# A change to a kernel

A Trainium2 kernel in raw Bass. Each change is traced through the code before it is run; then its result is given, and at the end why.

## The inputs

From the reference program:

~~~python
D_MODEL = 1024
BATCH = 1
SEQ = 512
DEPTH = 1
HEAD_DIM = 64
RWKV_WIDTH = D_MODEL // 2
RWKV_HEADS = RWKV_WIDTH // HEAD_DIM
ATTN_WIDTH = D_MODEL - RWKV_WIDTH
ATTN_HEADS = ATTN_WIDTH // HEAD_DIM
MIX_WIDTH = RWKV_WIDTH + ATTN_WIDTH
DECAY_RANK = 64
ICLR_RANK = 64
GATE_RANK = 128
RWKV_SPLITS = (RWKV_WIDTH, 2 * RWKV_WIDTH, 3 * RWKV_WIDTH, 3 * RWKV_WIDTH + DECAY_RANK, 3 * RWKV_WIDTH + DECAY_RANK + ICLR_RANK)
RWKV_COLS = 3 * RWKV_WIDTH + DECAY_RANK + ICLR_RANK + GATE_RANK
IN_COLS = RWKV_COLS + 3 * ATTN_WIDTH
DILATED_PATTERNS = ((128, 1), (512, 4), (2048, 16))
ROPE_THETA = 10000.0
PEER_HEADS = 8
PEER_N_KEYS = 128
PEER_N_EXPERTS = PEER_N_KEYS * PEER_N_KEYS
PEER_QUERY_DIM = 256
PEER_SUBKEY_DIM = PEER_QUERY_DIM // 2
PEER_TOPK = 16
PEER_TOKEN_BLOCK = 128
RMS_EPS = 1e-6
GN_EPS = 64e-5
kernel_name = 'hybrid_rwkv7_dilated_attn_peer'
_drawn_inputs = setup_inputs
def setup_inputs(seed: int = 0) -> dict:
    key = jax.random.key(seed)
    ks = jax.random.split(key, 22)
    L, D = DEPTH, D_MODEL
    f32 = jnp.float32
    def nrm(k, shape, scale):
        return jax.random.normal(k, shape, f32) * scale
    return {
        'x': nrm(ks[0], (BATCH, SEQ, D), 1.0),
        'norm_mix': 1.0 + nrm(ks[1], (L, D), 0.02),
        'w_in': nrm(ks[2], (L, D, IN_COLS), D ** -0.5),
        'rwkv_mu': jax.random.uniform(ks[3], (L, RWKV_COLS), f32),
        'rwkv_w0': jax.random.uniform(ks[4], (L, RWKV_WIDTH), f32, -6.0, -1.0),
        'rwkv_w_up': nrm(ks[5], (L, DECAY_RANK, RWKV_WIDTH), 0.1),
        'rwkv_a0': nrm(ks[6], (L, RWKV_WIDTH), 0.1),
        'rwkv_a_up': nrm(ks[7], (L, ICLR_RANK, RWKV_WIDTH), 0.5 * ICLR_RANK ** -0.5),
        'rwkv_g_up': nrm(ks[8], (L, GATE_RANK, RWKV_WIDTH), GATE_RANK ** -0.5),
        'rwkv_k_k': 0.85 + nrm(ks[9], (L, RWKV_WIDTH), 0.02),
        'rwkv_k_a': 1.0 + nrm(ks[10], (L, RWKV_WIDTH), 0.02),
        'rwkv_r_k': nrm(ks[11], (L, RWKV_HEADS, HEAD_DIM), 0.1),
        'rwkv_gn_w': 1.0 + nrm(ks[12], (L, RWKV_WIDTH), 0.02),
        'rwkv_gn_b': nrm(ks[13], (L, RWKV_WIDTH), 0.02),
        'w_out': nrm(ks[14], (L, MIX_WIDTH, D), MIX_WIDTH ** -0.5),
        'norm_ffn': 1.0 + nrm(ks[15], (L, D), 0.02),
        'peer_w_q': nrm(ks[16], (L, D, PEER_HEADS * PEER_QUERY_DIM), D ** -0.5),
        'peer_sub_keys': nrm(ks[17], (L, 2, PEER_N_KEYS, PEER_SUBKEY_DIM), PEER_SUBKEY_DIM ** -0.5),
        'peer_u': nrm(ks[18], (L, PEER_N_EXPERTS, D), D ** -0.5),
        'peer_v': nrm(ks[19], (L, PEER_N_EXPERTS, D), 0.5),
        'norm_final': 1.0 + nrm(ks[20], (D,), 0.02),
    }
def setup_inputs(seed=0):
    import zlib
    import numpy as np
    out = dict(_drawn_inputs(seed))
    spreads = {}
    factors = {}
    for name, (base, spread) in spreads.items():
        noise = np.random.default_rng([zlib.crc32(name.encode()), seed]).standard_normal(out[name].shape)
        drawn = base * np.exp(spread * noise) if base else spread * noise
        out[name] = jnp.asarray(drawn.astype(out[name].dtype))
    for name, factor in factors.items():
        out[name] = (out[name] * factor).astype(out[name].dtype)
    return out
~~~

## The kernel

This version passes the check below. Parts that the changes do not touch are left out, as marked.

~~~python
from contextlib import ExitStack
import concourse.bass as bass
import concourse.mybir as mybir
import numpy as np
F32 = mybir.dt.float32
F32R = mybir.dt.float32r
U32 = mybir.dt.uint32
ALU = mybir.AluOpType
ACT = mybir.ActivationFunctionType
AX = mybir.AxisListType.X
P = 128
D = 1024
T = 512
KT = D // P
TT = T // P
HD = 64
HP = 4
C = 64
NCH = T // C
NRW = 14
NQK = 8
NV = 4
NWIN = NRW + NQK + NV
PH = 8
TOPK = 16
NKEY = 128
NCAND = 64
RAW = 6
RQ = 4
SPL = 3
KAPPA = float(np.exp(-0.5))
RMS_EPS = 1e-6
GN_EPS = 64e-5
# ... lines 34 to 44 stand in the diff
    at = 0
    def put(name, a):
        nonlocal at
        a = np.asarray(a, np.float32)
        CONST_COLS[name] = (at, at + a.shape[1])
        at += a.shape[1]
        parts.append(a)
    r = np.arange(P)
    put("ident", np.eye(P))
# ... lines 54 to 63 left out
    put("iota", np.tile(np.arange(P), (P, 1)))
# ... lines 65 to 68 left out
    cols = []
    for delta in range(TT - 1, -1, -1):
# ... lines 71 to 74 left out
        cols.append(np.where(n > 0, np.log(np.maximum(n, 1)), -1e30))
    put("attn_bias", np.concatenate(cols, axis=1))
    put("keep", np.tile((np.arange(T) % C != 0), (P, 1)))
    s, t = r[:, None] % C, np.arange(C)[None, :]
    put("strict", s < t)
    put("inclusive", s <= t)
    for level in range(1, 6):
        m = 1 << level
        put(f"level{level}", (s // (2 * m) == t // (2 * m)) & (t // m < s // m))
# ... lines 84 to 89 stand in the diff
PARAM_COLS = {}
_at = 0
# ... lines 92 to 96 left out
class Steps:
    def __init__(self, eng, own, counts):
        self.eng, self.own, self.counts, self.last = eng, own, counts, None
    def do(self, ins, signal=None):
        sem = self.own if signal is None else signal
        ins.then_inc(sem, 1)
        self.counts[sem.name] = self.counts.get(sem.name, 0) + 1
        self.last = (sem, self.counts[sem.name])
    def settle(self):
        self.eng.wait_ge(*self.last)
# ... lines 107 to 113 left out
    S.cleared, S.stage = S.stage, []
def bc(ap, axis, n):
    ap = ap.unsqueeze(axis)
    shape = list(ap.shape)
    shape[axis] = n
    return ap.to_broadcast(shape)
# ... lines 120 to 128 left out
        last = nc.tensor.matmul(out[h], blocks[:, h], rhs, start=start, stop=stop)
    return last
def project(nc, S, dram):
    sem = S.sem
    with ExitStack() as ctx:
        def sb(name, shape, dt=F32):
            return ctx.enter_context(nc.sbuf_tensor(name, shape, dt))
# ... lines 136 to 150 left out
        s_raw = [sem(f"p_raw{i}") for i in range(RAW)]
        s_sq, s_ms, s_mean, s_rstd = sem("p_sq"), sem("p_ms"), sem("p_mean"), sem("p_rstd")
        s_xhi, s_xlo, s_col, s_colc = sem("p_xhi"), sem("p_xlo"), sem("p_col"), sem("p_colc")
        s_hi, s_lo, s_mm, s_out, s_zero = (sem("p_hi"), sem("p_lo"), sem("p_mm"), sem("p_out"),
                                                    sem("p_zero"))
        block = ctx.enter_context(nc.Block())
        @block.sync
        def _(sp):
            for n in range(NWIN):
                if n >= RAW:
                    sp.wait_ge(s_lo, n - RAW + 1)
                sp.dma_start(raw[:, n % RAW, :], dram["win_t"][n]).then_inc(s_raw[n % RAW], 16)
                if n == 0:
                    for q in range(4):
                        x = slice(2 * q, 2 * q + 2)
                        sp.dma_start(xt[:, x, :], dram["x_t"][:, x, :]).then_inc(s_x[q], 16)
                if n == 1:
                    sp.dma_start(S.consts[:, :], dram["consts"]).then_inc(s_const, 16)
                if n == 3:
                    sp.dma_start(S.up[:, :, :], dram["up"]).then_inc(s_rest, 16)
                    sp.dma_start(S.g_final[:, :], dram["g_final"]).then_inc(s_rest, 16)
        @block.gpsimd
        def _(pool):
            st = Steps(pool, S.own_pool, S.counts)
            st.do(pool.memset(zb[:, :, 0:1], 0.0), s_zero)
            st.do(pool.memset(S.q_padded[:, :, :], 0.0), s_zero)
        @block.scalar
        def _(act):
            st = Steps(act, S.own_act, S.counts)
            act.dma_start(S.params[:, :], dram["params"]).then_inc(s_param, 16)
            for n in range(NWIN):
                act.wait_ge(s_raw[n % RAW], 16 * (n // RAW + 1))
                if n >= SPL:
                    act.wait_ge(s_mm, n - SPL + 1)
                st.do(act.activation(w_hi[:, n % SPL, :], raw[:, n % RAW, :], ACT.Copy), s_hi)
# ... lines 186 to 197 left out
            act.wait_ge(s_mm, NWIN)
# ... lines 199 to 202 left out
        def _(dve):
# ... lines 204 to 211 left out
            def take(n):
# ... lines 213 to 217 left out
                if n == 0:
                    dve.wait_ge(s_zero, 1)
# ... lines 220 to 226 left out
            def rope(m):
# ... lines 228 to 234 left out
                if m == 0:
                    dve.wait_ge(s_zero, 2)
# ... lines 237 to 262 left out
        def _(pe):
            def swap(m):
                pe.wait_ge(s_out, NRW + m + 1)
# ... lines 266 to 269 left out
            for n in range(NWIN):
# ... lines 271 to 284 left out
                if n < NRW + NQK:
                    if n >= 3:
                        pe.wait_ge(s_out, n - 2)
# ... lines 288 to 304 left out
def attend(nc, S, dram):
    sem = S.sem
    with ExitStack() as ctx:
        def sb(name, shape, dt=F32):
            return ctx.enter_context(nc.sbuf_tensor(name, shape, dt))
# ... lines 310 to 314 left out
        den = sb("row_sum", [P, 32])
        rden = sb("row_inv", [P, 32])
# ... lines 317 to 323 stand in the diff
                h, t = divmod(u, TT)
                if u >= 3:
# ... lines 326 to 328 left out
            def turn(u):
# ... lines 330 to 336 left out
                last.then_inc(s_tr, 1)
# ... lines 338 to 357 left out
        def _(act):
            st = Steps(act, S.own_act, S.counts)
            def exps(u):
                t = u % TT
                act.wait_ge(s_neg, u + 1)
                st.do(act.activation(sm[:, u % R4, 0:(t + 1) * P], sm[:, u % R4, 0:(t + 1) * P], ACT.Exp,
                                     bias=nmx[:, u:u + 1], accum_out=den[:, u:u + 1]), s_exp)
            def take(u):
                h, t = divmod(u, TT)
                act.wait_ge(s_tr, u + 1)
# ... lines 368 to 385 left out
        def _(dve):
            st = Steps(dve, S.own_dve, S.counts)
            v = nc.vector
            for i in range(NU + 2):
                u, w = i, i - 2
                if u < NU:
                    t = u % TT
                    dve.wait_ge(s_sc, u + 1)
                    if u >= R4:
                        dve.wait_ge(s_tr, u - R4 + 1)
# ... lines 396 to 411 left out
def prepare(nc, S, dram):
    sem = S.sem
    with ExitStack() as ctx:
        def sb(name, shape, dt=F32):
            return ctx.enter_context(nc.sbuf_tensor(name, shape, dt))
# ... lines 417 to 425 left out
        R, K, V, WA, G = S.zm[:, 0:4, :], S.zm[:, 4:8, :], S.zm[:, 8:12, :], S.zm[:, 12, :], S.zm[:, 13, :]
# ... lines 427 to 431 left out
        block = ctx.enter_context(nc.Block())
        @block.tensor
        def _(pe):
# ... lines 435 to 465 left out
        def _(act):
# ... lines 467 to 486 left out
        def _(pool):
            st = Steps(pool, S.own_pool, S.counts)
            st.do(pool.tensor_scalar(omka[:, :], S.param_all("k_a"), -1.0, 1.0, ALU.mult, ALU.add), s_pd)
            pool.wait_ge(s_k, 1)
            st.do(pool.tensor_tensor(tmp[:, :, :], R, K, ALU.mult), s_rk)
        @block.vector
        def _(dve):
# ... lines 494 to 566 left out
def scan(nc, S, dram):
    sem = S.sem
    with ExitStack() as ctx:
        def sb(name, shape, dt=F32):
            return ctx.enter_context(nc.sbuf_tensor(name, shape, dt))
# ... lines 572 to 585 left out
        S.y_sq = S.zm[:, 8:10, :].rearrange("p a (g i) -> p (a g) i", i=HD)
# ... lines 587 to 590 left out
        s_zero, s_bd, s_bda, s_g, s_gev, s_tr, s_trev = (sem("s_zero"), sem("s_bd"), sem("s_bda"), sem("s_g"),
                                                         sem("s_gev"), sem("s_tr"), sem("s_trev"))
# ... lines 593 to 598 left out
        NL = 5
        par = [slice(0, C), slice(C, P)]
        block = ctx.enter_context(nc.Block())
# ... lines 602 to 606 left out
        def _(pool):
            st = Steps(pool, S.own_pool, S.counts)
            for buf in (bbd, kbd, lbd, rbtbd, aktbd, rktbd, abd, rbd):
                st.do(pool.memset(buf[:, :, :, :], 0.0), s_zero)
            st.do(pool.memset(st_s[:, 0, :, :], 0.0), s_zero)
            for ch in range(NCH):
                pool.wait_ge(s_tt0, 2 * (ch + 1))
                st.do(pool.tensor_tensor(ttbd[:, ch % HC], ttbd[:, ch % HC], bc(S.const("ident"), 1, HP), ALU.add),
                      s_eye)
            bonus = S.zm[:, 0:HP, :]
            st.do(pool.tensor_tensor(bonus, bonus, bc(S.param_all("gn_b"), 2, T), ALU.add))
        @block.tensor
        def _(pe):
            def products(ch):
# ... lines 621 to 625 left out
                for o, lhs in enumerate((aktbd[:, c], rktbd[:, c], ktbd[:, c % 2])):
                    for j in range(HP):
                        at = (o % 2) * HP * HD + j * HD
                        last = two_heads(nc, S.ps[:, 6 + o // 2, at:at + HD], lhs[:, j, :], S.v_chunk[:, ch, j, :])
                last.then_inc(s_pr, 1)
            for half in range(2):
# ... lines 632 to 635 left out
                for c in range(HC):
# ... lines 637 to 646 left out
                    last.then_inc(s_g, 1)
# ... lines 648 to 650 left out
                        nc.tensor.transpose(S.ps[:, 4, j * P:(j + 1) * P], bbd[:, c, j, :], S.const("ident"))
                    for j in range(HP):
                        last = nc.tensor.transpose(S.ps[:, 5, j * P:(j + 1) * P], kbd[:, c, j, :], S.const("ident"))
                    last.then_inc(s_tr, 1)
# ... lines 655 to 662 left out
                            last = nc.tensor.transpose(blocks(4 + c)[:, j, :], src[:, c, j, :], S.const("ident"))
# ... lines 664 to 720 left out
        def _(act):
            st = Steps(act, S.own_act, S.counts)
            for half in range(2):
                chunks = slice(half * HC, (half + 1) * HC)
                def take_products(ch):
                    act.wait_ge(s_pr, ch + 1)
                    c = ch % HC
                    for o in range(3):
                        at = (o % 2) * HP * HD
# ... lines 730 to 735 left out
                for c in range(HC):
                    ch = half * HC + c
                    act.wait_ge(s_tr, ch + 1)
# ... lines 739 to 745 left out
                act.wait_ge(s_zero, 9)
# ... lines 747 to 765 left out
        def _(dve):
            st = Steps(dve, S.own_dve, S.counts)
            v = nc.vector
            for half in range(2):
                if half:
                    dve.wait_ge(s_yo, HC)
                for i, (dst, src) in enumerate(((bbd, S.bs), (kbd, S.ks))):
                    if not half:
                        dve.wait_ge(s_zero, i + 1)
# ... lines 775 to 778 left out
                for c in range(HC):
                    ch = half * HC + c
                    dve.wait_ge(s_g, ch + 1)
                    g1 = S.ps[:, c % 2, :].rearrange("p (j w t) -> p j w t", j=HP, w=2)
                    g2 = S.ps[:, 2 + c % 2, :].rearrange("p (j w t) -> p j w t", j=HP, w=2)
                    for i, (dst, src, w, m) in enumerate(((lbd, g1, 0, "strict"), (rbtbd, g1, 1, "inclusive"),
                                                          (aktbd, g2, 0, "strict"), (rktbd, g2, 1, "inclusive"))):
                        if not ch:
                            dve.wait_ge(s_zero, 3 + i)
# ... lines 788 to 792 left out
                    dve.wait_ge(s_tr, ch + 1)
# ... lines 794 to 797 left out
                for level in range(NL):
# ... lines 799 to 804 left out
                    for c in range(HC):
                        dve.wait_ge(s_y, n + c + 1)
                        to = ttbd if level == NL - 1 else tbd
# ... lines 808 to 812 left out
                if not half:
                    dve.wait_ge(s_zero, 9)
# ... lines 815 to 839 left out
def normalise_heads(nc, S, dram):
    sem = S.sem
    s_tr = sem("n_tr")
    with nc.Block() as block:
# ... lines 844 to 849 left out
        def _(dve):
            st = Steps(dve, S.own_dve, S.counts)
            v = nc.vector
            for step in range(5):
                norm_step(S, dve, v, st, step, 1)
            for a in range(2):
                dve.wait_ge(s_tr, 2 + a + 1)
                for pp in range(2):
                    for h in range(2):
                        st.do(v.tensor_copy(*turned(1, a, pp, h)))
            st.settle()
            dve.wait_ge(S.y_taken, 8)
            for j in range(HP):
                st.do(v.scalar_tensor_tensor(M[:, j, :], M[:, j, :], S.param("gn_w", j), S.zm[:, j, :],
                                             ALU.mult, ALU.add))
            st.settle()
            st.do(v.tensor_tensor(M[:, 0:HP, :], M[:, 0:HP, :], S.gate[:, :, :], ALU.mult))
        @block.scalar
        def _(act):
            st = Steps(act, S.own_act, S.counts)
            for a in range(2):
                act.wait_ge(s_tr, a + 1)
                for pp in range(2):
                    for h in range(2):
                        to, src = turned(0, a, pp, h)
                        st.do(act.activation(to, src, ACT.Copy), S.y_taken)
                if a == 0:
                    act.wait_ge(S.y_var_ready, 2)
                    st.do(act.activation(S.y_var[:, 1, :], S.y_var[:, 1, :], ACT.Sqrt), S.y_std_ready)
        @block.tensor
        def _(pe):
            for q in range(2):
                pe.wait_ge(S.y_normed, q + 1)
                for a in range(2):
                    for c in range(4):
                        last = nc.tensor.transpose(
                            S.ps[:, 2 * a + q, c * P:(c + 1) * P],
                            S.y_chunk[:, 4 * q + c, 2 * a:2 * a + 2, :].rearrange("p j i -> p (j i)"),
                            S.const("ident"))
                    last.then_inc(s_tr, 1)
def mix(nc, S, dram):
    sem = S.sem
    with ExitStack() as ctx:
        def sb(name, shape, dt=F32):
            return ctx.enter_context(nc.sbuf_tensor(name, shape, dt))
# ... lines 895 to 906 left out
        s_ss, s_norm, s_sc, s_tr, s_thi, s_tlo = (sem("m_ss"), sem("m_norm"), sem("m_sc"),
                                                        sem("m_tr"), sem("m_thi"), sem("m_tlo"))
        block = ctx.enter_context(nc.Block())
        @block.sync
        def _(sp):
            for k in range(KT):
                if k >= 4:
                    sp.wait_ge(s_lo, k - 3)
                sp.dma_start(raw[:, k % 4, :], dram["wout"][k]).then_inc(s_raw[k % 4], 16)
                if k == 3:
                    sp.dma_start(S.h[:, :, :], dram["x"]).then_inc(s_x, 16)
                    sp.dma_start(S.xn_tok[:, :], dram["g_ffn_row"]).then_inc(s_grow, 16)
            for n in range(RQ):
                sp.dma_start(S.wq_raw[:, n, :], dram["wq_t"][n]).then_inc(S.wq_in[n], 16)
        @block.scalar
        def _(act):
            st = Steps(act, S.own_act, S.counts)
            for k in range(KT):
                st.do(act.activation(mx_hi[:, k, :], S.mixed[:, k, :], ACT.Copy), s_mhi)
                act.wait_ge(s_raw[k % 4], 16 * (k // 4 + 1))
                if k >= SPL:
                    act.wait_ge(s_mm, k - SPL + 1)
                st.do(act.activation(w_hi[:, k % SPL, :], raw[:, k % 4, :], ACT.Copy), s_hi)
            for t in range(TT):
                act.wait_ge(s_res, 2 * t + 2)
                if t:
                    st.settle()
                st.do(act.activation(sq[:, :], S.h[:, t, :], ACT.Square, accum_out=ss[:, t:t + 1]), s_ss)
            act.wait_ge(s_norm, 1)
            st.do(act.activation(ss[:, :], ss[:, :], ACT.Sqrt), s_norm)
            for k in range(KT):
                act.wait_ge(s_tr, k + 1)
                st.do(act.activation(S.xn_hi[:, k, :], S.ps[:, k, :], ACT.Copy, scale=S.param("g_ffn", k)), s_thi)
        @block.vector
        def _(dve):
# ... lines 942 to 971 left out
        def _(pe):
            for k in range(KT):
                pe.wait_ge(s_mlo, k + 1)
                pe.wait_ge(s_lo, k + 1)
                for o in range(8):
                    t, d = divmod(o, 2)
                    x, w = slice(t * P, (t + 1) * P), slice(d * T, (d + 1) * T)
                    last = three_pass(nc, S.ps[:, o, :], mx_hi[:, k, x], mx_lo[:, k, x], w_hi[:, k % SPL, w],
                                      w_lo[:, k % SPL, w], k == 0, k == KT - 1)
                    if k == KT - 1 or o == 7:
                        last.then_inc(s_mm, 1)
            pe.wait_ge(s_res, 8)
            pe.wait_ge(s_sc, TT)
            for k in range(KT):
                for t in range(TT):
                    last = nc.tensor.transpose(S.ps[:, k, t * P:(t + 1) * P], xs[:, t, k * P:(k + 1) * P],
                                               S.const("ident"))
                last.then_inc(s_tr, 1)
def route(nc, S, dram):
    sem = S.sem
    NQ = 2 * PH
    NW = NQ + NST
    NM = PH // 2
    TH = 2 * TT
    with ExitStack() as ctx:
        def sb(name, shape, dt=F32):
            return ctx.enter_context(nc.sbuf_tensor(name, shape, dt))
# ... lines 999 to 1012 left out
        posf = sb("pos_f", [P, 3, TH * TOPK])
        acc = sb("pos_acc", [P, 2, TH * TOPK])
        keyf = sb("key_table", [P, 2, TH, TOPK])
        delta = sb("row_steps", [P, TH, TOPK])
        wide = [sb(f"lookup{w}", [P, TH * TOPK, TOPK]) for w in range(2)]
        ex = sb("best_exp", [P, TT * PH, TOPK])
        small = sb("exp_sum", [P, TT * PH])
        tab = S.mixed[:, 0:3, :].rearrange("p w (t k) -> p w t k", k=PH * TOPK)
        s_k = sem("q_k")
# ... lines 1022 to 1029 stand in the diff
            sp.dma_start(keys[:, :, :], dram["keys_t"]).then_inc(s_k, 16)
            for n in range(NW):
                if n >= RQ:
                    sp.wait_ge(s_lo, n - RQ + 1)
                else:
                    continue
                src = dram["wq_t"][n] if n < NQ else dram["u_t"][:, n - NQ, :]
                sp.dma_start(raw[:, n % RQ, :], src).then_inc(s_raw[n % RQ], 16)
        @block.gpsimd
        def _(pool):
            st = Steps(pool, S.own_pool, S.counts)
            def weigh(m):
                for w in range(2):
                    pool.wait_ge(s_eq, 2 * m + w + 1)
                    x = wide[w][:, :, :].rearrange("p (h k) b -> p h k b", k=TOPK)
                    st.do(pool.tensor_tensor(x, x, bc((delta[:, :, :], keyf[:, 1, :, :])[w], 2, TOPK), ALU.mult),
                          s_mul)
            for n in range(NW):
                pool.wait_ge(s_hi, n + 1)
                st.do(pool.tensor_tensor(w_lo[:, n % SPL, :], raw[:, n % RQ, :], w_hi[:, n % SPL, :].bitcast(F32),
                                         ALU.subtract), s_lo)
                for m, after in enumerate((10, NQ - 1, NQ + 5)):
                    if n == after:
                        weigh(m)
        @block.scalar
        def _(act):
# ... lines 1056 to 1071 left out
            for n in range(NW + 1):
                if n < NW:
# ... lines 1074 to 1076 left out
                    st.do(act.activation(w_hi[:, n % SPL, :], raw[:, n % RQ, :], ACT.Copy), s_hi)
                if n == NW - 2:
                    act.wait_ge(s_sub, 1)
                    st.do(act.activation(ex[:, :, :], ex[:, :, :], ACT.Exp), s_e)
                if n > NQ:
                    take_hidden(n - 1)
                elif n >= 1:
# ... lines 1084 to 1092 stand in the diff
            def scores(h):
                pe.wait_ge(s_q, 2 * h + 2)
# ... lines 1095 to 1102 left out
            for n in range(NW):
# ... lines 1104 to 1106 left out
                tokens = T if n < NQ else TD
                for k in range(KT):
                    w = slice(k * P, (k + 1) * P)
                    last = three_pass(nc, S.ps[:, n % 3, 0:tokens], w_hi[:, n % SPL, w], w_lo[:, n % SPL, w],
                                      S.xn_hi[:, k, 0:tokens], S.xn_lo[:, k, 0:tokens], k == 0, k == KT - 1)
# ... lines 1112 to 1122 stand in the diff
            v = nc.vector
            both = [(t, c) for t in range(TT) for c in range(2)]
            def mark(m):
                pair = slice(2 * m, 2 * m + 2)
                st.do(v.tensor_copy(posf[:, 0, :].rearrange("p (t x) -> p t x", t=TT),
                                    pos[:, :, pair, :].rearrange("p t h k -> p t (h k)")))
                for i, low in enumerate((7, 3)):
# ... lines 1130 to 1158 left out
                st.do(v.tensor_tensor(wide[1][:, :, :], bc(S.const("iota")[:, 0:TOPK], 1, TH * TOPK),
                                      bc(acc[:, 0, :], 2, TOPK), ALU.is_equal), s_eq)
# ... lines 1161 to 1164 left out
            for h in range(PH):
# ... lines 1166 to 1197 left out
                if h % 2:
                    m = h // 2
                    if m:
                        for w in range(2):
                            dve.wait_ge(s_mul, 2 * m - 1 + w)
# ... lines 1203 to 1214 left out
            dve.wait_ge(s_e, 1)
            st.do(v.tensor_reduce(small[:, :], ex[:, :, :], AX, ALU.add))
# ... lines 1217 to 1219 left out
            st.do(v.tensor_tensor(tab[:, 2, :, :].rearrange("p t (h k) -> p (t h) k", h=PH), ex[:, :, :],
                                  bc(small[:, :], 2, TOPK), ALU.mult), s_keys)
            st.do(v.scalar_tensor_tensor(acc[:, 0, :], tab[:, 0, GT, :], float(NKEY), tab[:, 1, GT, :],
                                         ALU.mult, ALU.add))
# ... lines 1224 to 1321 stand in the diff
    GB = 3
    LAG = TOPK + 8
    BATCH = TOPK
    with ExitStack() as ctx:
        def sb(name, shape, dt=F32):
            return ctx.enter_context(nc.sbuf_tensor(name, shape, dt))
        u_raw = [*S.u_first, sb("u_raw", [P, D])[:, :]]
        v_raw = sb("v_raw", [P, VR, D])
        u_sel = sb("u_selected", [P, GB, D])
        products = sb("dot_products", [P, 2, D], mybir.dt.bfloat16)
        u_hi = sb("u_hi", [P, 2, D], F32R)
# ... lines 1333 to 1339 stand in the diff
        v_sel = sb("v_selected", [P, GB, D])
        h_sel = sb("hidden_selected", [P, NSEL])
        a_sel = sb("act_selected", [P, NSEL])
# ... lines 1343 to 1345 left out
        s_g = [sem(f"e_g{i}") for i in range(GR)]
        s_uhi, s_ulo, s_h, s_gelu, s_gated, s_ahi, s_alo = (sem("e_uhi"), sem("e_ulo"), sem("e_h"), sem("e_gelu"),
                                                            sem("e_gated"), sem("e_ahi"), sem("e_alo"))
        s_vhi, s_vlo, s_o, s_acc = sem("e_vhi"), sem("e_vlo"), sem("e_o"), sem("e_acc")
        s_ss, s_norm, s_sc, s_out = sem("e_ss"), sem("e_norm"), sem("e_sc"), sem("e_out")
        s_usel = [sem(f"e_usel{i}") for i in range(GB)]
        s_vsel = [sem(f"e_vsel{i}") for i in range(GB)]
        s_dot, s_act, s_mul, s_sum = sem("e_dot"), sem("e_act"), sem("e_mul"), sem("e_sum")
        block = ctx.enter_context(nc.Block())
        u_rows = dram["u_rows"]
        v_rows = dram["v"].rearrange("i j d -> (i j) d")
        def tile_of(n):
            return NST + n if n < NHID else n - NHID
# ... lines 1359 to 1363 left out
        def _(sp):
            def load_u(n):
                if n >= UR:
                    sp.wait_ge(s_ulo, n - UR + 1)
                if n >= 2:
                    sp.dma_start(u_raw[n % UR], dram["u_t"][:, tile_of(n), :]).then_inc(s_u[n % UR], 16)
            def load_v(n):
                if n >= VR:
                    sp.wait_ge(s_vlo, n - VR + 1)
                sp.dma_start(v_raw[:, n % VR, :], dram["v"][:, tile_of(n), :]).then_inc(s_v[n % VR], 16)
# ... lines 1374 to 1385 stand in the diff
                    load_u(n + 3)
                if n + 2 < NKEY:
                    load_v(n + 2)
            for t in (GT, *range(GT)):
                i = (t + 1) % TT
                sp.wait_ge(s_sc, i + 1)
                sp.dma_start(dram["out"][t * P:(t + 1) * P, :], S.h[:, t, :]).then_inc(s_out, 16)
            sp.wait_ge(s_out, 16 * TT)
        @block.gpsimd
        def _(pool):
            for i in range(NSEL + LAG):
                if i < NSEL:
                    if i >= GB:
                        pool.wait_ge(s_dot, i - GB + 1)
                    pool.indirect_dma_start(u_sel[:, i % GB, :], None, u_rows,
                                            bass.IndirectOffsetOnAxis(S.expert[:, i:i + 1], 0)).then_inc(
# ... lines 1402 to 1409 stand in the diff
                    pool.indirect_dma_start(v_sel[:, k % GB, :], None, v_rows,
                                            bass.IndirectOffsetOnAxis(S.expert[:, k:k + 1], 0)).then_inc(
                                                s_vsel[k % GB], 16)
        @block.scalar
        def _(act):
            def split_u(n):
# ... lines 1416 to 1418 left out
                act.activation(u_hi[:, n % 2, :], u_raw[n % UR], ACT.Copy).then_inc(s_uhi, 1)
            def selected(b):
                act.wait_ge(s_dot, BATCH * (b + 1))
                x = slice(b * BATCH, (b + 1) * BATCH)
                act.activation(a_sel[:, x], h_sel[:, x], ACT.Gelu).then_inc(s_act, 1)
            def square(t):
                act.activation(u_raw[2], S.h[:, t, :], ACT.Square, accum_out=ss[:, t:t + 1]).then_inc(s_ss, 1)
# ... lines 1426 to 1433 stand in the diff
                if n + 1 < NHID:
                    split_u(n + 1)
                if n < NHID:
# ... lines 1437 to 1439 left out
                    act.activation(act_g[:, n % 2, :], S.ps[:, n % 2, 0:TD], ACT.Gelu).then_inc(s_gelu, 1)
# ... lines 1441 to 1443 left out
                act.activation(v_hi[:, n % 2, :], v_raw[:, n % VR, :], ACT.Copy).then_inc(s_vhi, 1)
                act.wait_ge(s_gated, n + 1)
                act.activation(a_hi[:, n % 2, :], act_g[:, n % 2, :], ACT.Copy).then_inc(s_ahi, 1)
# ... lines 1447 to 1449 left out
            act.wait_ge(s_sum, NSEL)
# ... lines 1451 to 1458 left out
        def _(dve):
# ... lines 1460 to 1464 left out
            def dot(i):
# ... lines 1466 to 1468 left out
                v.tensor_tensor_reduce(products[:, i % 2, :], u_sel[:, i % GB, :], S.xn_tok[:, :], 1.0, 0.0, ALU.mult,
                                       ALU.add, h_sel[:, i:i + 1]).then_inc(s_dot, 1)
            def combine(k):
                b = k // BATCH
                if k % BATCH == 0:
                    x = slice(b * BATCH, (b + 1) * BATCH)
                    dve.wait_ge(s_act, b + 1)
                    v.tensor_tensor(a_sel[:, x], a_sel[:, x], S.gate_tok[:, x], ALU.mult).then_inc(s_mul, 1)
                    dve.wait_ge(s_mul, b + 1)
                dve.wait_ge(s_vsel[k % GB], 16 * (k // GB + 1))
                if k:
# ... lines 1480 to 1487 stand in the diff
                if n + 1 < NHID:
                    split_u(n + 1)
                some = range(steps_before(n), steps_before(n + 1))
                for i in some:
                    if i < NSEL:
                        dot(i)
                if n < NHID:
                    dve.wait_ge(s_gelu, n + 1)
                    hidden = act_g[:, p, :]
                else:
# ... lines 1498 to 1506 stand in the diff
                dve.wait_ge(s_ahi, n + 1)
                v.tensor_tensor(a_lo[:, p, :], act_g[:, p, :], a_hi[:, p, :].bitcast(F32),
# ... lines 1509 to 1512 left out
            st = Steps(dve, S.own_dve, S.counts)
# ... lines 1514 to 1522 left out
            dve.wait_ge(s_o, NKEY)
            for t in range(GT):
                for d in range(2):
                    w = slice(d * T, (d + 1) * T)
                    v.tensor_tensor(S.h[:, t, w], S.h[:, t, w], S.ps[:, out_bank(t, d), :], ALU.add).then_inc(s_acc, 1)
# ... lines 1528 to 1531 left out
        def _(pe):
            def hidden(n):
# ... lines 1534 to 1558 left out
def build(nc, dram):
    with ExitStack() as ctx:
        def sb(name, shape, dt=F32):
            return ctx.enter_context(nc.sbuf_tensor(name, shape, dt))
        S = Shared()
        S.counts = {}
        S.stage, S.cleared = [], []
        def stage_sem(name):
            S.stage.append(nc.alloc_semaphore(name=name))
            return S.stage[-1]
        S.sem = lambda name: ctx.enter_context(nc.semaphore(name))
        S.wq_in = [S.sem(f"q_raw{i}") for i in range(RQ)]
# ... lines 1571 to 1577 stand in the diff
        S.consts = sb("consts", [P, NCONST])
        S.params = sb("params", [P, NPARAM])
        S.g_final = sb("g_final", [P, D])
        S.const = lambda name: S.consts[:, CONST_COLS[name][0]:CONST_COLS[name][1]]
        S.param = lambda name, j: S.params[:, PARAM_COLS[name][0] + j:PARAM_COLS[name][0] + j + 1]
        S.param_all = lambda name: S.params[:, PARAM_COLS[name][0]:PARAM_COLS[name][1]]
        with ExitStack() as front:
            def sf(name, shape, dt=F32):
                return front.enter_context(nc.sbuf_tensor(name, shape, dt))
            S.mixed = sf("mixed", [P, KT, T])
            S.q_padded = S.mixed
            with ExitStack() as rwkv:
                def sr(name, shape, dt=F32):
                    return rwkv.enter_context(nc.sbuf_tensor(name, shape, dt))
                S.up = sr("up_weights", [P, 3, T])
                S.zm = sr("z_mixed", [P, NRW, T])
                with ExitStack() as attn:
                    S.qk = attn.enter_context(nc.sbuf_tensor("qk", [P, NQK, T], F32))
                    S.v_tok = attn.enter_context(nc.sbuf_tensor("v_tok", [P, TT, T], F32))
                    project(nc, S, dram)
                    next_stage(nc, S)
                    attend(nc, S, dram)
                    next_stage(nc, S)
                S.gate = sr("gate", [P, HP, T])
# ... lines 1602 to 1613 left out
                normalise_heads(nc, S, dram)
                next_stage(nc, S)
# ... lines 1616 to 1634 stand in the diff
    import concourse.bacc as bacc
    from concourse.bass_utils import run_bass_kernel_spmd
    a = {k: np.ascontiguousarray(v) for k, v in inputs.items()}
    f = np.ascontiguousarray
    x = a["x"][0]
    w_in = a["w_in"][0]
    cols = (NRW + NQK) * P
    win_cols = w_in[:, :cols].reshape(KT, P, NRW + NQK, P).transpose(2, 1, 0, 3).reshape(NRW + NQK, P, D)
    win_v = w_in[:, cols:].reshape(NV, 2, P, T).transpose(0, 2, 1, 3).reshape(NV, P, D)
# ... lines 1644 to 1652 left out
    arrays = {
# ... lines 1654 to 1661 left out
        "wq_t": f(a["peer_w_q"][0].reshape(KT, P, 2 * PH, P).transpose(2, 1, 0, 3).reshape(2 * PH, P, D)),
        "keys_t": f(a["peer_sub_keys"][0].transpose(2, 0, 1)),
        "u_t": f(a["peer_u"][0].reshape(NKEY, NKEY, KT, P).transpose(3, 1, 2, 0).reshape(P, NKEY, D)),
        "v": f(a["peer_v"][0].reshape(NKEY, NKEY, D)),
        "u_rows": f(a["peer_u"][0]),
        "g_ffn_row": f(np.broadcast_to(a["norm_ffn"][0][None, :], (P, D))),
    }
    nc = bacc.Bacc("TRN2", target_bir_lowering=False, num_devices=1)
# ... lines 1670 to 1678 stand in the diff
~~~

## The check

Each version is built for the chip and then run in the instruction-level simulator with its race detector on. The run must end, and the outputs must be finite and agree with the reference within bounds. A version can fail by a data race, a semaphore race, a deadlock, NaN or inf, wrong values, a read of memory that it has not written, or a refusal by the build. The simulator fills memory that was never written with NaN and refuses most reads of bytes that still belong to an earlier tile.

## Change 1, to the kernel above

~~~diff
--- before.py
+++ after.py
@@ -34,11 +34,10 @@
 LOWEST = -3.0e38
 GT = TT - 1
 TD = GT * P
-SW = 64
-NSW = TD // SW
 NST = 12
 NHID = NKEY - NST
 NSEL = PH * TOPK
+NZERO = 16
 CONST_COLS = {}
 def build_constants():
     parts = []
@@ -84,6 +83,7 @@
     put("level0_t", (s // 2 == t // 2) & (s < t))
     starts = [0, 16, 24, 32, 40, 44, 48, 52] + list(range(56, 64))
     put("row_starts", np.tile(starts, (P, 1)))
+    put("token", np.arange(GT)[None, :] * P + r[:, None])
     return np.concatenate(parts, axis=1)
 build_constants()
 NCONST = max(b for _, b in CONST_COLS.values())
@@ -317,7 +317,17 @@
         s_sc, s_bias, s_neg, s_exp, s_prob = sem("a_sc"), sem("a_bias"), sem("a_neg"), sem("a_exp"), sem("a_prob")
         s_tr, s_pt, s_pv, s_mix = sem("a_tr"), sem("a_pt"), sem("a_pv"), sem("a_mix")
         NU = 8 * TT
+        zero = sb("zero", [P, NKEY // NZERO, TD])
         block = ctx.enter_context(nc.Block())
+        @block.gpsimd
+        def _(pool):
+            pool.memset(zero[:, :, :], 0.0).then_inc(S.zero_ready, 1)
+        @block.sync
+        def _(sp):
+            sp.wait_ge(S.zero_ready, 1)
+            for n in range(NZERO):
+                js = slice(n * NKEY // NZERO, (n + 1) * NKEY // NZERO)
+                sp.dma_start(dram["gates_in"][:, js, :], zero[:, :, :]).then_inc(S.gates_zeroed, 16)
         @block.tensor
         def _(pe):
             def scores(u):
@@ -1022,8 +1032,7 @@
         s_raw = S.wq_in
         s_hi, s_lo, s_mm, s_q, s_s, s_sev, s_top = (sem("q_hi"), sem("q_lo"), sem("q_mm"), sem("q_q"), sem("q_s"),
                                                     sem("q_sev"), sem("q_top"))
-        s_sub, s_e, s_eq, s_mul, s_keys, s_tr, s_out = (
-            sem("q_sub"), sem("q_e"), sem("q_eq"), sem("q_mul"), sem("q_keys"), sem("q_tr"), sem("q_out"))
+        s_sub, s_e, s_eq, s_mul, s_keys = sem("q_sub"), sem("q_e"), sem("q_eq"), sem("q_mul"), sem("q_keys")
         block = ctx.enter_context(nc.Block())
         @block.sync
         def _(sp):
@@ -1084,9 +1093,6 @@
                     take_q(n - 1)
                     if n % 2 == 0:
                         take_scores(n // 2 - 1)
-            for i, w in enumerate((1, 0, 2)):
-                act.wait_ge(s_tr, i + 1)
-                st.do(act.activation(S.tab[:, w, 0:TD], S.ps[:, 5 + w, 0:TD], ACT.Copy), s_out)
         @block.tensor
         def _(pe):
             pe.wait_ge(s_k, 16)
@@ -1112,11 +1118,6 @@
                 last.then_inc(s_mm, 1)
                 if n < NQ and n % 2:
                     scores(n // 2)
-            for w in (1, 0, 2):
-                pe.wait_ge(s_keys, (2 * NM, 2 * NM - 1, 2 * NM + 1)[w])
-                for t in range(GT):
-                    last = nc.tensor.transpose(S.ps[:, 5 + w, t * P:(t + 1) * P], tab[:, w, t, :], S.const("ident"))
-                last.then_inc(s_tr, 1)
         @block.vector
         def _(dve):
             st = Steps(dve, S.own_dve, S.counts)
@@ -1224,98 +1225,35 @@
             st.settle()
             st.do(v.tensor_copy(S.expert[:, :], acc[:, 0, :]))
             st.do(v.tensor_copy(S.gate_tok[:, :], tab[:, 2, GT, :]))
-def spread(nc, S, dram):
+            place = tab[:, 0, 0:GT, :]
+            st.do(v.scalar_tensor_tensor(place, tab[:, 1, 0:GT, :], float(NKEY), place, ALU.mult, ALU.add))
+            st.settle()
+            for t in range(GT):
+                st.do(v.tensor_scalar(S.address[:, t, :], tab[:, 0, t, :], float(TD), S.const("token")[:, t:t + 1],
+                                      ALU.mult, ALU.add))
+def scatter(nc, S, dram):
     sem = S.sem
-    Q = 8
-    R = 4
-    NQ = SW // Q
-    with ExitStack() as ctx:
-        def sb(name, shape, dt=F32):
-            return ctx.enter_context(nc.sbuf_tensor(name, shape, dt))
-        rows = [sb(f"onehot_rows{i}", [P, Q, NKEY]) for i in range(R)]
-        cols = [sb(f"gated_cols{i}", [P, Q, NKEY]) for i in range(R)]
-        stage = [sb(f"gate_stage{i}", [P, NKEY, SW]) for i in range(2)]
-        minus_row = S.mixed[:, 4, :]
-        RA = R - 1
-        s_onehot, s_rows, s_cols, s_rows_act = sem("w_onehot"), sem("w_rows"), sem("w_cols"), sem("w_rows_act")
-        s_minus, s_dist = S.own_dve, S.own_act
-        minus_ready = S.counts[s_minus.name] + 1
-        dist_before = S.counts[s_dist.name]
-        s_used, s_taken = sem("w_used"), sem("w_taken")
-        s_out = S.gates_out
-        block = ctx.enter_context(nc.Block())
-        tab = S.tab
-        iota = bc(S.const("iota"), 1, Q)
-        def steps(eng, s, step):
-            with eng.Fori(0, NQ // R) as i:
-                for e in range(R):
-                    step(i + s * (NQ // R), e, (R * i + e) * Q)
-        @block.vector
-        def _(dve):
-            Steps(dve, s_minus, S.counts).do(nc.vector.tensor_scalar(minus_row[:, 0:TD], tab[:, 0, 0:TD], -1.0, None, ALU.mult))
-            for s in range(NSW):
-                def step(r, e, tok):
-                    dve.wait_ge(s_used, R * r + e + 1)
-                    for w, to, done in ((1, cols[e], s_onehot), (0, rows[e], s_rows))[:1 if e == RA else 2]:
-                        nc.vector.tensor_tensor(to[:, :, :], iota, bc(tab[:, w, bass.ds(s * SW + tok, Q)], 2, NKEY),
-                                                ALU.is_equal).then_inc(done, 1)
-                steps(dve, s, step)
-        @block.gpsimd
-        def _(pool):
-            for s in range(NSW):
-                def step(r, e, tok):
-                    pool.wait_ge(s_onehot, R * r + e + 1)
-                    pool.tensor_tensor(cols[e][:, :, :], cols[e][:, :, :],
-                                       bc(tab[:, 2, bass.ds(s * SW + tok, Q)], 2, NKEY), ALU.mult).then_inc(s_cols, 1)
-                steps(pool, s, step)
-        @block.tensor
-        def _(pe):
-            pe.nop().then_inc(s_used, R)
-            for s in range(NSW):
-                def step(r, e, tok):
-                    if e == RA:
-                        pe.wait_ge(s_rows_act, r + 1)
-                    else:
-                        pe.wait_ge(s_rows, RA * r + e + 1)
-                    pe.wait_ge(s_cols, R * r + e + 1)
-                    pe.wait_ge(s_taken, R * r + e + 1)
-                    for q in range(Q):
-                        b, at = divmod(q * P, T)
-                        last = nc.tensor.matmul(S.ps[:, 2 * e + b, at:at + P], rows[e][:, q, :], cols[e][:, q, :],
-                                                start=True, stop=True)
-                    last.then_inc(s_used, 1)
-                steps(pe, s, step)
-        @block.scalar
-        def _(act):
-            act.nop().then_inc(s_taken, R)
-            def mark_rows(r, tok):
-                act.wait_ge(s_used, R * r + RA + 1)
-                for q in range(Q):
-                    act.activation(rows[RA][:, q, :], S.const("iota"), ACT.Abs,
-                                   bias=minus_row[:, bass.ds(tok + q, 1)]).then_inc(s_dist, 1)
-                act.wait_ge(s_dist, Q * (r + 1) + dist_before)
-                act.activation(rows[RA][:, :, :], rows[RA][:, :, :], ACT.Relu, bias=1.0,
-                               scale=-1.0).then_inc(s_rows_act, 1)
-            act.wait_ge(s_minus, minus_ready)
-            for s in range(NSW):
-                if s >= 2:
-                    act.wait_ge(s_out[s % 2], 16 * (s // 2))
-                def step(r, e, tok):
-                    if e == 0:
-                        mark_rows(r, tok + RA * Q + s * SW)
-                    act.wait_ge(s_used, R * r + e + R + 1)
-                    act.activation(stage[s % 2][:, :, bass.ds(tok, Q)].rearrange("p j t -> p t j"),
-                                   S.ps[:, 2 * e:2 * e + 2, :].rearrange("p b (t j) -> p (b t) j", j=NKEY),
-                                   ACT.Copy).then_inc(s_taken, 1)
-                steps(act, s, step)
-        S.counts[s_dist.name] += Q * NSW * NQ // R
+    s_add = [sem(f"w_add{t}") for t in range(GT)]
+    with nc.Block() as block:
         @block.sync
         def _(sp):
             for n in range(2):
                 sp.dma_start(S.u_first[n], dram["u_t"][:, NST + n, :]).then_inc(S.u_in[n], 16)
-            for s in range(NSW):
-                sp.wait_ge(s_taken, R + NQ * (s + 1))
-                sp.dma_start(dram["gates"][s], stage[s % 2][:, :, :]).then_inc(s_out[s % 2], 16)
+        @block.gpsimd
+        def _(pool):
+            pool.wait_ge(S.gates_zeroed, 16 * NZERO)
+            for h in range(PH):
+                for t in range(GT):
+                    if h:
+                        pool.wait_ge(s_add[t], 16 * TOPK * h)
+                    for k in range(h * TOPK, (h + 1) * TOPK):
+                        pool.indirect_dma_start(dram["gate_cells"],
+                                                bass.IndirectOffsetOnAxis(S.address[:, t, k:k + 1], 0),
+                                                S.gate_value[:, t, k:k + 1], None,
+                                                compute_op=ALU.add).then_inc(s_add[t], 16)
+            for t in range(GT):
+                pool.wait_ge(s_add[t], 16 * TOPK * PH)
+            pool.nop().then_inc(S.gates_out, 1)
 def experts(nc, S, dram):
     sem = S.sem
     UR = VR = GR = 3
@@ -1333,7 +1271,7 @@
         u_lo = sb("u_lo", [P, 2, D], F32R)
         v_hi = sb("v_hi", [P, 2, D], F32R)
         v_lo = sb("v_lo", [P, 2, D], F32R)
-        gates = sb("gates", [P, GR, NSW, SW])
+        gates = sb("gates", [P, GR, TD])
         act_g = sb("hidden", [P, 2, TD])
         a_hi = sb("a_hi", [P, 2, TD], F32R)
         a_lo = sb("a_lo", [P, 2, TD], F32R)
@@ -1374,12 +1312,11 @@
             def load_gates(n):
                 if n >= GR:
                     sp.wait_ge(s_gated, n - GR + 1)
-                sp.dma_start(gates[:, n % GR, :, :], dram["gates_in"][:, :, tile_of(n), :]).then_inc(s_g[n % GR], 16)
+                sp.dma_start(gates[:, n % GR, :], dram["gates_in"][:, tile_of(n), :]).then_inc(s_g[n % GR], 16)
             load_v(0)
             load_u(2)
             load_v(1)
-            for e in range(2):
-                sp.wait_ge(S.gates_out[e], 16 * (NSW // 2))
+            sp.wait_ge(S.gates_out, 1)
             for n in range(NKEY):
                 load_gates(n)
                 if n + 3 < NHID:
@@ -1402,8 +1339,7 @@
                                                 s_usel[i % GB], 16)
                 k = i - LAG
                 if k == 0:
-                    for e in range(2):
-                        pool.wait_ge(S.gates_out[e], 16 * (NSW // 2))
+                    pool.wait_ge(S.gates_out, 1)
                 if k >= 0:
                     if k >= GB:
                         pool.wait_ge(s_sum, k - GB + 1)
@@ -1426,8 +1362,7 @@
             def root(i, t):
                 act.wait_ge(s_norm, 2 * i + 1)
                 act.activation(ss[:, t:t + 1], ss[:, t:t + 1], ACT.Sqrt).then_inc(s_norm, 1)
-            for e in range(2):
-                act.wait_ge(S.gates_out[e], 16 * (NSW // 2))
+            act.wait_ge(S.gates_out, 1)
             split_u(0)
             dots = 0
             for n in range(NKEY):
@@ -1480,8 +1415,7 @@
                     dve.wait_ge(s_sum, k)
                 v.scalar_tensor_tensor(S.h[:, GT, :], v_sel[:, k % GB, :], a_sel[:, k:k + 1], S.h[:, GT, :], ALU.mult,
                                        ALU.add).then_inc(s_sum, 1)
-            for e in range(2):
-                dve.wait_ge(S.gates_out[e], 16 * (NSW // 2))
+            dve.wait_ge(S.gates_out, 1)
             split_u(0)
             for n in range(NKEY):
                 p = n % 2
@@ -1498,9 +1432,7 @@
                     dve.wait_ge(s_alo, n - 1)
                     hidden = S.stash[:, n - NHID, :]
                 dve.wait_ge(s_g[n % GR], 16 * (n // GR + 1))
-                v.tensor_tensor(act_g[:, p, :].rearrange("p (s t) -> p s t", t=SW),
-                                hidden.rearrange("p (s t) -> p s t", t=SW), gates[:, n % GR, :, :],
-                                ALU.mult).then_inc(s_gated, 1)
+                v.tensor_tensor(act_g[:, p, :], hidden, gates[:, n % GR, :], ALU.mult).then_inc(s_gated, 1)
                 dve.wait_ge(s_vhi, n + 1)
                 v.tensor_tensor(v_lo[:, p, :], v_raw[:, n % VR, :], v_hi[:, p, :].bitcast(F32),
                                 ALU.subtract).then_inc(s_vlo, 1)
@@ -1571,7 +1503,7 @@
         S.u_in = [S.sem(f"e_u{i}") for i in range(2)]
         S.y_var_ready, S.y_std_ready, S.y_normed, S.y_taken = (S.sem("n_var"), S.sem("n_std"), S.sem("n_y"),
                                                                S.sem("n_taken"))
-        S.gates_out = [S.sem(f"w_out{i}") for i in range(2)]
+        S.gates_out, S.gates_zeroed, S.zero_ready = S.sem("w_out"), S.sem("w_zeroed"), S.sem("w_zero")
         S.own_dve, S.own_act, S.own_pool = S.sem("own_dve"), S.sem("own_act"), S.sem("own_pool")
         S.sem = stage_sem
         S.ps = ctx.enter_context(nc.psum_tensor("ps", [P, 8, 512], F32))
@@ -1616,19 +1548,20 @@
             S.h = sf("h", [P, TT, D])
             S.xn_hi = sf("xn2_hi", [P, KT, T], F32R)
             S.xn_lo = sf("xn2_lo", [P, KT, T], F32R)
-            S.tab = S.mixed[:, 5:8, :]
+            S.gate_value = S.mixed[:, 2, :].rearrange("p (t k) -> p t k", k=NSEL)
+            S.address = sf("gate_address", [P, GT, NSEL], U32)
             S.stash = sf("hidden_stash", [P, NST, TD])
             S.xn_tok = sf("xn_tok", [P, D])
             S.expert = sf("expert_index", [P, NSEL], U32)
             S.gate_tok = sf("gate_tok", [P, NSEL])
-            S.u_first = [S.mixed[:, 2 * n:2 * n + 2, :].rearrange("p a x -> p (a x)") for n in range(2)]
+            S.u_first = [S.mixed[:, 2 * n + 4:2 * n + 6, :].rearrange("p a x -> p (a x)") for n in range(2)]
             with ExitStack() as queries:
                 S.wq_raw = queries.enter_context(nc.sbuf_tensor("wq_raw", [P, RQ, D], F32))
                 mix(nc, S, dram)
                 next_stage(nc, S)
                 route(nc, S, dram)
                 next_stage(nc, S)
-            spread(nc, S, dram)
+            scatter(nc, S, dram)
             next_stage(nc, S)
             experts(nc, S, dram)
 def kernel(**inputs):
@@ -1670,9 +1603,9 @@
     dram = {k: nc.dram_tensor(f"in_{k}", v.shape, mybir.dt.from_np(v.dtype), kind="ExternalInput").ap()
             for k, v in arrays.items()}
     dram["out"] = nc.dram_tensor("out_h", (T, D), F32, kind="ExternalOutput").ap()
-    gates = nc.dram_tensor("gate_matrix", (NSW, P, NKEY, SW), F32, kind="Internal").ap()
-    dram["gates"] = gates
-    dram["gates_in"] = gates.rearrange("s p j t -> p s j t")
+    gates = nc.dram_tensor("gate_matrix", (NKEY, P, TD), F32, kind="Internal").ap()
+    dram["gates_in"] = gates.rearrange("j p t -> p j t")
+    dram["gate_cells"] = gates.rearrange("j p (t o) -> (j p t) o", o=1)
     build(nc, dram)
     r = run_bass_kernel_spmd(nc, [{f"in_{k}": v for k, v in arrays.items()}], core_ids=[0])
     return r.results[0]["out_h"].reshape(1, T, D)
~~~

### Trace

1. Hunks in order.
- Constants: SW and NSW go, NZERO = 16 comes.
- Constant table: "token" gets GT = 3 columns holding t*128 + p.
- attend: gains SBUF `zero` [P, 8, 384], a Pool memset, and 16 SP stores from it to DRAM; semaphores zero_ready and gates_zeroed.
- route: loses s_tr and s_out, the PE transposes into PSUM banks 5 to 7 and the ScalarE copies; gains two VectorE steps that make S.address (U32).
- spread: replaced by scatter, with 384 accumulating indirect DMAs and semaphores s_add[0..2].
- experts: gates become [P, 3, 384], and four engines wait for gates_out ≥ 1.
- build: gates_out becomes one semaphore; S.tab goes; gate_value, address and a moved u_first come; the DRAM matrix is (128, 128, 384).

2. Const "token". `S.const("token")[:, t:t+1]` is a [P,1] fp32 operand beside an immediate. NCONST is computed from the table, so the width follows. Row p, column t holds t*128 + p, the token number. Closed by the put line.

3. Does the address name the right cell? `u_t` is transposed (3,1,2,0), so tile j holds experts i*128 + j. The expert index is tab0*128 + tab1, so i = tab0 and j = tab1. The new `place` is tab1*128 + tab0 = j*128 + i, and address = place*384 + token. `gate_cells` is "(j p t)", with cell j*128*384 + i*384 + t. They match. The largest is 16383*384 + 383 = 6291455, below 2^24, so exact in VectorE's fp32.

4. Ordering on VectorE. `place` overwrites tab[:, 0, 0:GT, :] in place, element for element. The acc step before it reads only tab row GT, other bytes. The printed settle precedes the expert copy, another settle follows `place`, and the three tensor_scalar steps come after that. With the PE transposes gone, nobody else reads tab in route; the Act copies that waited on s_tr went with them, so no wait is orphaned. s_keys is still incremented, and no printed wait remains on it.

5. Do S.mixed rows collide? tab takes rows 0 to 2, gate_value is row 2, and u_first moves to rows 4 to 7. In scatter the two SP loads write rows 4 to 7 while Pool DMAs read row 2. Disjoint; the gate values were written as tab[:, 2] by VectorE.

6. Accumulation. Each DMA covers 128 partitions, so 128 different tokens and no repeated cell. Within one head, the 16 picks are distinct expert pairs. For h = 1, t = 0 the wait is s_add[0] ≥ 256, exactly the 16 DMAs of 16 from h = 0; for h = 7 it is 1792; the last wait is 2048. Every wait asks for the full total issued so far, so no partial count can meet it. The Trainium skill's DMA page warns that an accumulate loses a write landing in between, and requires unique indices; the per-t waits supply both. Zeroing comes first: `pool.wait_ge(S.gates_zeroed, 16 * NZERO)` = 256, all 16 stores. The target is reachable by Pool, whose software queue is the one that accumulates.

7. experts. `gates_in[:, tile, :]` is [P, 384] and so is gates[:, slot, :]. The nop that raises gates_out runs after Pool's three waits for 2048, and those waits are DMA completions, so the reader is ordered. hidden is [P, 384] in both branches.

8. Space. zero is 8*384*4 = 12288 bytes per partition, address 1536; scatter drops the large stage buffers. The total in attend cannot be formed from the printed lines.

9. The zero buffer's life. `zero = sb("zero", ...)` belongs to attend's ExitStack. SP does `sp.wait_ge(S.zero_ready, 1)`, then issues 16 stores, each `.then_inc(S.gates_zeroed, 16)`, and its function ends. Trip 0 stores j 0 to 7, trip 8 stores 64 to 71, trip 15 stores 120 to 127; each reads all 12288 bytes per partition, 1.5 MiB. Together they move 24 MiB, which at about 358 GB/s is some 70 µs. Is there a wait for gates_zeroed before attend releases zero? The only printed wait is Pool's, in scatter, several stages later. No added line puts one in prepare or scan.

10. Does Block end or next_stage cover it? The body of next_stage is largely left out. The printed code treats DMAs as outliving a block: mix starts wq_raw loads that route waits for through S.wq_in, and wq_raw is held in an outer stack; the old spread's stage stores were waited for again by four engines in experts. The skill's DMA page says the ordering available is the completion semaphore; an engine running out of instructions is none.

11. Are the bytes reused? After attend, its buffers, qk and v_tok (24 KiB) are freed. S.gate (8 KiB) follows, then prepare's buffers and scan's. scan's Pool memsets bbd, kbd, lbd, rbtbd, aktbd, rktbd, abd and rbd; these are block-diagonal buffers with 128-wide blocks, and S.bs, S.ks and S.v_chunk stand beside them. That is far more than the freed region. Exact offsets are not printed, but some of those tiles should land on zero's 12 KiB. Such a write has nothing ordering it after the SP stores' reads: a write after read across DMA and engine. If the stores are still running, nonzero data would also enter the gate matrix.

12. Weighing. Addressing, counts and accumulation close. What remains is the release of `zero` with up to 16 stores unwaited. The unordered overwrite in prepare or scan comes before scatter and before any output, so a data race is the first failure expected; wrong gates would be its consequence. The doubt is the unseen next_stage and offsets, and how the detector treats 384 scattered accumulates into one DRAM tensor.

Verdict before the run: it fails with a data race (chance of passing: 35 in 100).

### Result

The version read memory that it had not written, or went out of bounds.

~~~text
RuntimeError: Attempt to read data for sbuf tensor zero (id: 31) accessed memory that's potentially conflicting with
  - prepare_tmp (line 426, 
~~~

## Trying a fix

Steps 9 to 11: the cut message refuses a read of `zero` (id 31) because its bytes also belong to `prepare_tmp` (line 426), allocated after `attend` released them. SP needs one wait for all 16 * 16 = 256 counts before its function ends.

~~~diff
--- before.py
+++ after.py
@@ -329,4 +329,5 @@
                 js = slice(n * NKEY // NZERO, (n + 1) * NKEY // NZERO)
                 sp.dma_start(dram["gates_in"][:, js, :], zero[:, :, :]).then_inc(S.gates_zeroed, 16)
+            sp.wait_ge(S.gates_zeroed, 16 * NZERO)
         @block.tensor
         def _(pe):
~~~

The wait asks for the full 256, so every store has read `zero` before SP leaves `attend`; the stage boundary, left out, likely holds the other engines for SP. Nothing else changes in counts or space, and all 16 stores are issued before the wait, so it can be met. The remaining risk lies in `scatter`: its 384 accumulating stores into one DRAM tensor have not yet been reached by a run. Chance of passing: 70 in 100.

The patched version passed the check.

The run confirms that SP's wait for 256 inside `attend` is enough for the check; the patched version was not run on a chip. It cures the fault: `zero` stays allocated until all 16 stores have landed. That the stage boundary holds the other engines for SP was a guess at left-out lines. The patch gives up any overlap of those stores with `prepare`. Opening `zero` in the `rwkv` stack, with the same wait before that stack closes, is another place; it was not run, and whether the space allows it cannot be formed from the printed lines.

## Why change 1 failed

The deciding rule comes from the Trainium skill's DMA page: the ordering available to the author is the completion semaphore, at its full count. The bytes that a DMA reads must not be written by an engine's compute on a later tensor until the DMA is known complete, here by a wait for that count; keeping the buffer allocated until then is one way to ensure it. Before the change `attend` had no zero buffer and no such stores, so its scope could close without this wait.

A chip is exposed too: Pool writes `tmp` in prepare, and a late store could carry those values into the gate matrix. Whether one would be that late on a chip is not run.

The trace in hindsight. Steps 9 to 11 reached the cause: "Is there a wait for gates_zeroed before attend releases zero?" The error is in step 12, which calls it "a data race" and never weighs the memory-ownership check. The check as printed says the simulator also refuses "most reads of bytes that still belong to an earlier tile". The message shows a refusal of a related case: a read through the released `zero` of bytes that conflict with a later tensor.

Step 11 named prepare's buffers only in passing. It listed scan's memsets and called those buffers "far more than the freed region", which rests on sizes that are not printed, while prepare, the very next stage, prints `pool.tensor_tensor(tmp[:, :, :], R, K, ALU.mult)`.

Step 6 says of the accumulate rule and the unique indices that "the per-t waits supply both", which is false for the second: the waits order one head's DMAs after the last head's, while uniqueness comes from the addresses, 128 different tokens in each DMA.

Step 12's doubt about 384 accumulates into one DRAM tensor did not show up as a second fault: the patched version leaves `scatter` alone, and it passed.

To carry over. When a change lets a DMA read an SBUF buffer opened in a stage's own scope, look for a wait on that DMA's full completion count before the scope closes, or at least one that is ordered before the first write of any tensor that takes the bytes. Here the only wait, Pool's in `scatter`, came after `prepare` and `scan`, so it protected the destination only. Where this checker is used, weigh its refusal of released bytes beside a race report.
